# A change to a kernel

A Trainium2 kernel in Tile. Each change is traced through the code before it is run; then its result is given, and at the end why.

## The inputs

From the reference program:

~~~python
D_MODEL = 2048
BATCH = 1
SEQ = 512
DEPTH = 2
GRID_W = 64
CTX_LEN = 256
HEAD_DIM = 128
N_GROUPS = 4
GROUP_HEADS = D_MODEL // (N_GROUPS * HEAD_DIM)
GROUP_WIDTH = GROUP_HEADS * HEAD_DIM
MIX_WIDTH = N_GROUPS * GROUP_WIDTH
KV_HEADS = 2
KV_WIDTH = KV_HEADS * HEAD_DIM
DIFF_DIM = HEAD_DIM // 2
WINDOW = 128
Q_BLOCK = 128
NA_WIN_H = 8
NA_WIN_W = 16
NA_COL_BLOCK = 16
NA_KEY_COLS = NA_COL_BLOCK + NA_WIN_W
ROPE_THETA = 10000.0
EPS = 1e-6
NEG_INF = -1e30
IN_SIZES = (GROUP_WIDTH, GROUP_WIDTH, GROUP_WIDTH,
            GROUP_WIDTH, KV_WIDTH, KV_WIDTH,
            GROUP_WIDTH, GROUP_WIDTH, GROUP_WIDTH,
            GROUP_WIDTH, KV_WIDTH, KV_WIDTH,
            MIX_WIDTH)
IN_WIDTH = sum(IN_SIZES)
kernel_name = 'hybrid_parallel_group_dit_block'
_drawn_inputs = setup_inputs
def setup_inputs(seed: int = 0) -> dict:
    key = jax.random.key(seed)
    ks = jax.random.split(key, 20)
    f32 = jnp.float32
    nrm = lambda k, shape: jax.random.normal(k, shape, f32)
    return {
        'x': nrm(ks[0], (BATCH, SEQ, D_MODEL)),
        'c': nrm(ks[1], (BATCH, D_MODEL)),
        'ctx': nrm(ks[2], (BATCH, CTX_LEN, D_MODEL)),
        'c_ctx': nrm(ks[3], (D_MODEL,)),
        'w_mod': nrm(ks[4], (DEPTH, D_MODEL, 3 * D_MODEL)) * (0.5 * D_MODEL ** -0.5),
        'b_mod': nrm(ks[5], (DEPTH, 3 * D_MODEL)) * 0.02,
        'pre_norm_g': 1.0 + 0.02 * nrm(ks[6], (DEPTH, D_MODEL)),
        'w_in': nrm(ks[7], (DEPTH, D_MODEL, IN_WIDTH)) * D_MODEL ** -0.5,
        'diff_lambda_q1': nrm(ks[8], (DEPTH, DIFF_DIM)) * 0.1,
        'diff_lambda_k1': nrm(ks[9], (DEPTH, DIFF_DIM)) * 0.1,
        'diff_lambda_q2': nrm(ks[10], (DEPTH, DIFF_DIM)) * 0.1,
        'diff_lambda_k2': nrm(ks[11], (DEPTH, DIFF_DIM)) * 0.1,
        'diff_subln_g': 1.0 + 0.02 * nrm(ks[12], (DEPTH, HEAD_DIM)),
        'win_sink': nrm(ks[13], (DEPTH, GROUP_HEADS)) * 0.5,
        'na_rpb': nrm(ks[14], (DEPTH, GROUP_HEADS, 2 * NA_WIN_H - 1, 2 * NA_WIN_W - 1)) * 0.1,
        'qk_q_norm_g': 1.0 + 0.02 * nrm(ks[15], (DEPTH, HEAD_DIM)),
        'qk_k_norm_g': 1.0 + 0.02 * nrm(ks[16], (DEPTH, HEAD_DIM)),
        'w_out': nrm(ks[17], (DEPTH, MIX_WIDTH, D_MODEL)) * MIX_WIDTH ** -0.5,
        'post_norm_g': 1.0 + 0.02 * nrm(ks[18], (DEPTH, D_MODEL)),
    }
def setup_inputs(seed=0):
    import zlib
    import numpy as np
    out = dict(_drawn_inputs(seed))
    spreads = {}
    factors = {'pre_norm_g': 5.307,
     'diff_lambda_q1': 5.529,
     'diff_lambda_k1': 4.15,
     'diff_lambda_q2': 3.84,
     'diff_lambda_k2': 5.176,
     'diff_subln_g': 8.0,
     'win_sink': 8.0,
     'na_rpb': 8.0,
     'qk_q_norm_g': 8.0,
     'qk_k_norm_g': 8.0,
     'post_norm_g': 6.616}
    for name, (base, spread) in spreads.items():
        noise = np.random.default_rng([zlib.crc32(name.encode()), seed]).standard_normal(out[name].shape)
        drawn = base * np.exp(spread * noise) if base else spread * noise
        out[name] = __import__('jax').numpy.asarray(drawn.astype(out[name].dtype))
    for name, factor in factors.items():
        out[name] = (out[name] * factor).astype(out[name].dtype)
    return out
~~~

## The kernel

This version passes the check below. Parts that the changes do not touch are left out, as marked.

~~~python
import math
from contextlib import ExitStack
from itertools import zip_longest
import numpy as np
import concourse.bass as bass
import concourse.tile as tile
from concourse import mybir
F32 = mybir.dt.float32
F32R = mybir.dt.float32r
I32 = mybir.dt.int32
AF = mybir.ActivationFunctionType
ALU = mybir.AluOpType
AX = mybir.AxisListType.X
PSUM = bass.MemoryType.PSUM
P = 128
D = 2048
KT = 16
SEQ = 512
CTX = 256
TOK = SEQ + CTX
NT = SEQ // P
NC = CTX // P
DEPTH = 2
EPS = 1e-6
HSC = 128 ** -0.5
ASC = 64 ** -0.5
QA, KA, VA = 0, 4, 8
QB, KB, VB = 12, 16, 18
QC, KC, VC = 20, 24, 28
QD, KD, VD = 32, 36, 38
GATE = 40
HT = 384
ORDER = (1, 6, 2, 5, 7, 3, 4)
START = (1, 2, 6, 5, 7, 3, 4)
CHAIN = {1: 0, 2: 0, 6: 1, 5: 1, 3: 1, 7: 2, 4: 2}
FIRST, LAST = (1, 6, 7), (2, 3, 4)
RAWS = 6
def column(t):
    return (t // 2, (t % 2) * P) if t < NT else (t - NT, 2 * P)
def lat_of(x):
    return x[:, :, 0:2 * P]
def ctx_of(x):
    return x[:, :, 2 * P:HT]
class Lent:
    TAGS = {"mraw": ("wr", RAWS), "macc": ("wsum", 2)}
    def __init__(self, kernel):
        self.k = kernel
    def tile(self, shape, dtype, tag, bufs, name):
        if tag not in self.TAGS:
            return self.k.x3()
        tag, bufs = self.TAGS[tag]
        return self.k.wp.tile(shape, dtype, tag=tag, bufs=bufs, name=name)
def fit(ap, like):
    return ap.rearrange("p (h t) -> p h t", h=like.shape[1]) if len(like.shape) == 3 else ap
class Kernel:
    def __init__(self, tc, a):
        self.tc, self.nc, self.a = tc, tc.nc, a
    def later(self, n, fn):
        self.delayed.append([n, fn])
    def tick(self):
        due = [d for d in self.delayed if d[0] <= 0]
        self.delayed = [d for d in self.delayed if d[0] > 0]
        for d in self.delayed:
            d[0] -= 1
        for d in due:
            d[1]()
    def flush(self):
        while self.delayed:
            self.tick()
    def drive(self, slots, *sides):
        sides = [[x if isinstance(x, tuple) else (1, x) for x in side] for side in sides]
        total = [sum(w for w, _ in side) for side in sides]
        done, pos = [0] * len(sides), [0] * len(sides)
        for i, fn in enumerate(slots):
            fn()
            self.tick()
            for j, side in enumerate(sides):
                while done[j] < len(side) and (pos[j] * len(slots) < total[j] * (i + 1) or i == len(slots) - 1):
                    w, step = side[done[j]]
                    step()
# ... lines 81 to 89 stand in the diff
        self.lq.append((g, 0, (kind, key)))
        self.wq.append((kind, g, key))
    def weights_ahead(self):
        while self.wsplit < len(self.wq) and self.wsplit <= self.wpos + self.look:
            kind, g, key = self.wq[self.wsplit]
            if kind == "og" and not self.og_open:
                break
            if not (self.split_product(g, key) if kind == "st" else self.split_one(kind, g, key)):
                break
            self.wsplit += 1
        while self.load_one():
            pass
    def need(self, g, i):
        while i not in g:
            if not self.load_one():
                return False
        return True
    def retire(self, g, i):
        del g[i]
        self.live -= 1
    def new_pair(self):
        hi = self.wp.tile([P, 512], F32R, tag="wh", bufs=4, name="wh")
# ... lines 112 to 138 stand in the diff
                    self.sums(other)
        return True
    def split_one(self, kind, g, key):
        if not self.need(g, 0):
            return False
        raw = g[0]
        if kind == "og":
            l, s, k = key
            hi, lo = self.og[s, k] = self.og_tiles(s, k)
        else:
            hi, lo = self.new_pair()
        self.split(hi, lo, raw)
        self.retire(g, 0)
        return True
    def load_one(self):
        nc, a = self.nc, self.a
        if self.live >= self.raws or self.wload >= len(self.lq):
            return False
        g, i, (kind, key) = self.lq[self.wload]
        if kind == "og" and key not in self.stored:
# ... lines 159 to 166 stand in the diff
        else:
            l, s, k = key
            w0, w = ((0, SEQ), (SEQ, CTX))[s]
            raw = raw[:, 0:w]
            nc.sync.dma_start(raw, self.ogd[l, k, :, w0:w0 + w])
        g[i] = raw
        self.live += 1
        self.wload += 1
        return True
    def weight(self):
        self.weights_ahead()
        while self.wq[self.wpos][0] == "og":
            self.wpos += 1
            self.weights_ahead()
        w = self.ws.pop(self.wpos)
        self.wpos += 1
        return w
    def operand(self, n):
        o = (n - 1) * 8 * HT
        return [self.arena[:, o + i * 4 * HT:o + (i + 1) * 4 * HT].rearrange("p (j t) -> p j t", j=4) for i in (0, 1)]
    def og_tiles(self, s, k):
        n = self.order.index(k)
        o, w = (n * 1024, SEQ) if s == 0 else (n * 1024, CTX)
        if s and (n < 9 or n == KT - 1):
            o = KT * 1024 + min(n, 9) * 512
        return self.arena[:, o:o + w], self.arena[:, o + w:o + 2 * w]
    def bank(self, i, w=512):
        return self.ps[:, i, 0:w]
    def tbank(self):
        self.tb = (self.tb + 1) % len(self.tbanks)
        return self.ps[:, self.tbanks[self.tb], :]
    def small(self, shape):
        w = 1
        for s in shape[1:]:
            w *= s
        assert w <= 8
        t = self.sp.tile([P, 8], F32, tag="small", bufs=16, name="small")
        return t[:, :w]
    def split_to(self, dst, sl, src, scale=None):
        self.split(fit(dst["h"][:, sl], src), fit(dst["l"][:, sl], src), src, scale)
        dst["ready"] = dst.get("ready", 0) + sl.stop - sl.start
    def split_subs(self, dst, sl, src, scale=None):
        V, A = self.nc.vector, self.nc.scalar
        a, b = slice(0, 64), slice(64, P)
        def at(t, r):
            return fit(t[r, sl], src)
        if "d" not in dst:
            for t, r, o in ((dst["h"], a, b), (dst["l"], b, a)):
                A.activation(at(t, r), src[r], AF.Copy)
                V.tensor_sub(at(t, o), src[r], at(t, r).bitcast(F32))
        else:
            for t, lo, r, o in ((dst["h"], dst["l"], a, b), (dst["d"], dst["m"], b, a)):
                A.activation(at(t, r), src[r], AF.Copy, scale=scale)
                V.scalar_tensor_tensor(at(lo, r), src[r], scale, at(t, r).bitcast(F32), op0=ALU.mult, op1=ALU.subtract)
                A.activation(at(t, o), src[r], AF.Copy, scale=scale)
                A.activation(at(lo, o), at(lo, r).bitcast(F32), AF.Copy)
        dst["ready"] = dst.get("ready", 0) + sl.stop - sl.start
    def split(self, hi, lo, src, scale=None):
        nc = self.nc
        if scale is None:
            nc.scalar.activation(hi, src, AF.Copy)
            nc.vector.tensor_sub(lo, src, hi.bitcast(F32))
        else:
            nc.scalar.activation(hi, src, AF.Copy, scale=scale)
            nc.vector.scalar_tensor_tensor(lo, src, scale, hi.bitcast(F32), op0=ALU.mult, op1=ALU.subtract)
    def mm3(self, out, lh, ll, rh, rl, start, stop, parts=False):
        mm = self.nc.tensor.matmul
        mm(out, lh, rh, start=start, stop=False, skip_group_check=parts)
        mm(out, lh, rl, start=False, stop=False, skip_group_check=parts)
        return mm(out, ll, rh, start=False, stop=stop, skip_group_check=parts)
    def run(self):
        tc, nc, a = self.tc, self.nc, self.a
        with ExitStack() as es:
            base = self.base = es.enter_context(tc.tile_pool(name="base", bufs=1))
            self.wp = es.enter_context(tc.tile_pool(name="wp", bufs=1))
            self.cp = es.enter_context(tc.tile_pool(name="cp", bufs=1))
            self.sp = es.enter_context(tc.tile_pool(name="sp", bufs=1))
            self.dp = es.enter_context(tc.tile_pool(name="dp", bufs=1, space=bass.MemoryType.DRAM))
            psp = es.enter_context(tc.tile_pool(name="psp", bufs=1, space=PSUM))
            self.ps = psp.tile([P, 8, 512], F32, name="ps")
            self.delayed = []
            self.wq, self.lq, self.ws = [], [], {}
            self.wpos = self.wsplit = self.wload = self.live = 0
            self.og, self.stored = {}, set()
            self.raws, self.og_open, self.anchors = RAWS, False, [None, None]
# ... lines 252 to 285 left out
    def plan(self):
        self.units = []
        for kind, q0, k0, v0, g0 in (("A", QA, KA, VA, 0), ("D", QD, KD, VD, 12), ("B", QB, KB, VB, 4), ("C", QC, KC, VC, 8)):
            for h in range(4):
                kv = h if kind in "AC" else h // 2
                pairs = [(("k", k0 + kv), ("v", v0 + kv))] if kind in "AC" or h % 2 == 0 else []
                self.units.append((kind, h, g0 + h, pairs + [(("q", q0 + h), ("g", GATE + g0 + h))]))
        self.order = [u[2] for u in self.units]
        for l in range(DEPTH):
            pairs = [p for u in self.units for p in u[3]]
            for i, ((_, b1), (_, b2)) in enumerate(pairs):
                self.push_pair(l, 0, b1, b2, ORDER if i else START)
# ... lines 298 to 308 left out
    def mod_columns(self, l, kind, c4, ps):
# ... lines 310 to 312 left out
        ns = ps.shape[2]
        if kind == 2:
            t = self.small([P, ns, 4])
            cols = t.rearrange("p (s j) -> p s j", s=ns)
            for s in range(ns):
                nc.vector.tensor_add(cols[:, s], ps[:, :, s], bcol)
# ... lines 319 to 327 left out
        for s in range(ns):
            if kind == 0:
                nc.vector.tensor_add(self.mB[:, l, s, k], ps[:, :, s], bcol)
                continue
            t = self.small([P, 4])
            nc.vector.tensor_add(t, ps[:, :, s], bcol)
            nc.vector.scalar_tensor_tensor(self.mA[:, l, s, k], t, 1.0, self.preg[:, l, k], op0=ALU.add, op1=ALU.mult)
    def mod_steps(self, jobs):
# ... lines 336 to 345 left out
        def step(i):
# ... lines 347 to 354 left out
            raw = raws.pop(i)
            for acc, s in zip(accs[j], streams):
                col = self.sc[:, k, s:s + 1]
                if k == 0:
                    nc.vector.tensor_scalar(acc, raw, col, None, op0=ALU.mult)
                else:
                    nc.vector.scalar_tensor_tensor(acc, raw, col, acc, op0=ALU.mult, op1=ALU.add)
        out = []
        for i, (j, k) in enumerate(seq):
            out.append(lambda i=i: step(i))
# ... lines 365 to 367 left out
    def mod_finish(self, job, accs, fold=True):
        nc = self.nc
        l, kind, c4, streams = job
        ns = len(streams)
        if not fold or ns == 1:
            ps = self.tbank()
            for j in range(4):
                for i in range(ns):
                    nc.tensor.matmul(ps[:, ns * j + i:ns * j + i + 1], accs[i][:, j * P:(j + 1) * P], self.ones[:, 0:1], start=True, stop=True)
            self.mod_columns(l, kind, c4, ps[:, 0:4 * ns].rearrange("p (j s) -> p j s", s=ns))
# ... lines 378 to 385 left out
        def sums():
            ps = self.tbank()
            for j in range(4):
                nc.tensor.matmul(ps[:, ns * j:ns * j + ns], t[:, j * P:(j + 1) * P], col, start=True, stop=True)
            self.mod_columns(l, kind, c4, ps[:, 0:4 * ns].rearrange("p (j s) -> p j s", s=ns))
        self.later(2, sums)
    def heads_setup(self):
        nc, a, base = self.nc, self.a, self.base
        self.nlam = base.tile([P, DEPTH], F32, name="nlam")
        self.subg = base.tile([P, DEPTH], F32, name="subg")
        self.qg = base.tile([P, DEPTH], F32, name="qg")
        self.kg = base.tile([P, DEPTH], F32, name="kg")
        self.sink = base.tile([P, DEPTH, 8], F32, name="sink")
        nc.sync.dma_start(self.subg, a["subg"])
        nc.sync.dma_start(self.qg, a["qg"])
        nc.sync.dma_start(self.kg, a["kg"])
        nc.sync.dma_start(self.sink[:, :, 0:4], a["sink"].partition_broadcast(P))
        nc.vector.tensor_scalar(self.sink[:, :, 4:8], self.sink[:, :, 0:4], -1.0, None, op0=ALU.mult)
        with self.tc.tile_pool(name="lam", bufs=1, reuse_waits="tile") as lp:
            lt = lp.tile([P, 4, DEPTH, 64], F32, name="lt")
            pr = lp.tile([P, 2, DEPTH, 64], F32, name="pr")
            sm = lp.tile([P, 2, DEPTH], F32, name="sm")
            nc.sync.dma_start(lt, a["lam"].partition_broadcast(P))
            for i in range(2):
                nc.vector.tensor_mul(pr[:, i], lt[:, 2 * i], lt[:, 2 * i + 1])
            nc.vector.reduce_sum(sm, pr, axis=AX)
            nc.scalar.activation(sm, sm, AF.Exp)
            nc.vector.tensor_sub(self.nlam, sm[:, 1], sm[:, 0])
        for l in range(DEPTH):
            li = 0.8 - 0.6 * math.exp(-0.3 * l)
            nc.vector.tensor_scalar(self.nlam[:, l:l + 1], self.nlam[:, l:l + 1], li, None, op0=ALU.subtract)
            nc.vector.tensor_scalar(self.subg[:, l:l + 1], self.subg[:, l:l + 1], 0.5 * (1.0 - li), None, op0=ALU.mult)
    def rsqrt(self, r, x, then=None):
        V = self.nc.vector
        u = self.small(r.shape)
        def newton():
            V.tensor_mul(u, r, r)
            V.scalar_tensor_tensor(u, u, -0.5, x, op0=ALU.mult, op1=ALU.mult)
            V.scalar_tensor_tensor(r, u, 1.5, r, op0=ALU.add, op1=ALU.mult)
        V.tensor_scalar(r.bitcast(I32), x.bitcast(I32), 1, None, op0=ALU.logical_shift_right)
        V.tensor_scalar(r.bitcast(I32), r.bitcast(I32), -1.0, 1597463007.0, op0=ALU.mult, op1=ALU.add)
        if then is None:
            for _ in range(3):
                newton()
        else:
            for n in range(3):
                self.later(n, newton)
            self.later(2, then)
    def rstd_of(self, out, ss, n, eps=EPS, then=None):
        x = self.small(out.shape)
        self.nc.vector.tensor_scalar(x, ss, 1.0 / n, eps, op0=ALU.mult, op1=ALU.add)
        self.rsqrt(out, x, then)
    def context_n(self, k, tiles, t):
        nc = self.nc
        for i, ht in enumerate(tiles):
            nc.tensor.transpose(t[:, i * P:(i + 1) * P], ht[:, k * P:(k + 1) * P], self.ident)
        cn = self.op.tile([P, CTX], F32, tag="cn", bufs=3, name="cn")
        nc.scalar.activation(cn, t, AF.Copy)
        nc.sync.dma_start(self.cnd[k], cn)
    def token_n(self, l, k, tiles, n, t):
        nc = self.nc
        nc.sync.dma_start(ctx_of(n), self.cnd[k].rearrange("p (h t) -> p h t", h=2))
        for i, ht in enumerate(tiles):
            nc.tensor.transpose(t[:, i * P:(i + 1) * P], ht[:, k * P:(k + 1) * P], self.ident)
        for s, view, src in ((0, lat_of(n), fit(t, n)), (1, ctx_of(n), ctx_of(n))):
            nc.scalar.activation(view, src, AF.Identity, scale=self.mA[:, l, s, k:k + 1], bias=self.mB[:, l, s, k:k + 1])
    def token_half(self, l, k, tiles, h, n, t):
        nc = self.nc
        nc.sync.dma_start(n[:, 2 * P:HT], self.cnd[k, :, h * P:(h + 1) * P])
        for i in range(2):
            nc.tensor.transpose(t[:, i * P:(i + 1) * P], tiles[2 * h + i][:, k * P:(k + 1) * P], self.ident)
        for s, view, src in ((0, n[:, 0:2 * P], t[:, 0:2 * P]), (1, n[:, 2 * P:HT], n[:, 2 * P:HT])):
            nc.scalar.activation(view, src, AF.Identity, scale=self.mA[:, l, s, k:k + 1], bias=self.mB[:, l, s, k:k + 1])
    def token_sums(self, ns, ts, what):
        add = self.nc.vector
        def step(j):
            (b11, b12), (b21, b22) = ns[j], ns[4 + j]
            x, y = ts[j]
            if what == 1:
                add.tensor_sub(x, b12, b11)
                add.tensor_sub(y, b22, x)
# ... lines 467 to 473 stand in the diff
        def step(j):
            if n in (1, 2, 3):
# ... lines 476 to 482 stand in the diff
        out[6] += self.token_sums(ns, ts, 4)
        out[5] += self.token_sums(ns, ts, 3)
        return out
    def plain(self, j):
        o = j * 2 * TOK
        return [[self.arena[:, o + i * TOK + a:o + i * TOK + b] for i in (0, 1)] for a, b in ((0, SEQ), (SEQ, TOK))]
    def second(self, ns):
        def step(j):
            for (hi, lo), src in zip(self.plain(j), (lat_of(ns[j]), ctx_of(ns[j]))):
                self.split(fit(hi, src), fit(lo, src), src)
        return {n: [lambda j=j: step(j) for j in (2 * n - 2, 2 * n - 1)] for n in (1, 2, 3, 4)}
    def prologue(self):
        tc, nc, a = self.tc, self.nc, self.a
        self.stage = ExitStack()
        ph = self.ph = self.mp = self.stage.enter_context(tc.tile_pool(name="ph0", bufs=1, reuse_waits="tile"))
        raws, xs = {}, []
        seq = [(c4, kind, kk) for c4 in range(2) for kk in range(8) for kind in (1, 0)]
        self.np = 0
        def load(upto):
            while self.np < min(upto, len(seq)):
                c4, kind, kk = seq[self.np]
                raw = raws[seq[self.np]] = ph.tile([P, 2, 512], F32, tag="mr", bufs=5, name="mr")
                col0 = kind * D + c4 * 512
                nc.sync.dma_start(raw, a["w_mod"][0, kk * 256:(kk + 1) * 256, col0:col0 + 512].rearrange("(k p) c -> p k c", p=P))
                self.np += 1
        def load_x(k):
            x = ph.tile([P, 2, HT], F32, tag="x", bufs=KT, name="x")
            nc.sync.dma_start(lat_of(x), a["xt"][k, :, 0:SEQ].rearrange("p (h t) -> p h t", h=2))
            nc.sync.dma_start(ctx_of(x), a["xt"][k, :, SEQ:TOK].rearrange("p (h t) -> p h t", h=2))
            xs.append(x)
        load(4)
        tot = self.cp.tile([P, 2, HT], F32, tag="c", bufs=4, name="tot")
        def squares(k):
            if k == 0:
                nc.scalar.activation(tot, xs[k], AF.Square)
                return
            sq = self.cp.tile([P, 2, HT], F32, tag="c", bufs=4, name="sq")
            nc.scalar.activation(sq, xs[k], AF.Square)
            nc.vector.tensor_add(tot, tot, sq)
        def mods(c4, kk):
            for kind in (1, 0):
                for k in (2 * kk, 2 * kk + 1):
                    raw = raws[c4, kind, kk][:, k % 2]
                    nc.tensor.matmul(self.ps[0:2, 2 * c4 + 1 - kind, :], self.sc[:, k, :], raw, start=k == 0, stop=k == KT - 1)
            load(self.np + 2)
        def columns(c4):
            for kind in (1, 0):
                row = ph.tile([P, 512], F32, tag="mraw", bufs=3, name="row")[0:2]
                nc.scalar.activation(row, self.ps[0:2, 2 * c4 + 1 - kind, :], AF.Copy)
                ps = self.tbank()
                for j in range(4):
                    nc.tensor.transpose(ps[:, 2 * j:2 * j + 2], row[:, j * P:(j + 1) * P], self.ident[0:2, 0:2])
                self.mod_columns(0, kind, c4, ps[:, 0:8].rearrange("p (j s) -> p j s", s=2))
        def normalise():
            ss = self.bank(7, NT + NC)
            for h in range(2):
                for i in range(3):
                    nc.tensor.matmul(ss[:, 3 * h + i:3 * h + i + 1], tot[:, h, i * P:(i + 1) * P], self.ones[:, 0:1], start=True, stop=True)
            rs = self.sp.tile([P, NT + NC], F32, tag="prs", name="prs")
            self.rstd_of(rs, ss, D)
            out = []
            for h in range(2):
                dg = self.diag(rs[:, 3 * h:3 * h + 3], HT, lambda: ph.tile([P, 512], F32, tag="mraw", bufs=3, name="dg"))
                out.append(self.bcast(dg, self.bank((4, 7)[h])))
            return out
        def xhat(k):
            for h in range(2):
                nc.vector.tensor_mul(xs[k][:, h], xs[k][:, h], scales[h])
        def modulate(k):
            for s, view in enumerate((lat_of(xs[k]), ctx_of(xs[k]))):
                nc.scalar.activation(view, view, AF.Identity, scale=self.mA[:, 0, s, k:k + 1], bias=self.mB[:, 0, s, k:k + 1])
        self.tbanks, self.tb = [5, 6], 0
        for k in range(KT):
            load_x(k)
            squares(k)
            if k % 2:
                mods(0, k // 2)
        columns(0)
        scales = normalise()
        for kk in range(8):
            mods(1, kk)
            xhat(kk)
            if kk < 4:
                modulate(kk)
        columns(1)
        for k in range(4, 8):
            modulate(k)
        ns = [[x[:, 0], x[:, 1]] for x in xs[:8]]
        pairs = [ph.tile([P, 2, 512], F32, tag="mr", bufs=5, name="tt") for _ in range(4)]
        ts = [[t[:, 0, 0:HT], t[:, 1, 0:HT]] for t in pairs]
        for fn in self.token_sums(ns, ts, 1):
            fn()
        self.first, self.rest = self.reloads(ns, ts), []
        self.ns2 = xs[8:]
        late = [lambda k=k: xhat(k) for k in range(8, KT)]
        late += self.mod_steps([(0, kind, c, (0, 1)) for c in (2, 3) for kind in (1, 0)]) + [lambda: None] * 8
        late += [lambda k=k: modulate(k) for k in range(8, KT)]
        self.late = late + self.mod_steps([(1, 1, 3, (0, 1))])
    def next_layer(self, l, tiles, tail):
        op = self.op
        rows = [op.tile([P, D], F32, tag="h", bufs=4, name="n") for _ in range(2)]
        ns = [[rows[k // 5][:, k % 5 * HT:(k % 5 + 1) * HT]] for k in range(8)]
        first = [lambda k=k: self.token_half(l, k, tiles, 0, ns[k][0], self.bank(1 + k % 2)) for k in range(8)]
        for a, b in zip_longest(tail, [None] * 8 + first):
            for fn in (a, b):
                if fn is not None:
                    fn()
        more = [op.tile([P, D], F32, tag="h", bufs=4, name="n") for _ in range(2)]
        for k in range(8):
            ns[k].append(more[k // 5][:, k % 5 * HT:(k % 5 + 1) * HT])
        ts = [t[:, o * HT:(o + 1) * HT] for t in (rows[1], more[1]) for o in (3, 4)]
        ts += [op.tile([P, 512], F32, tag="gp", bufs=3, name="tt")[:, 0:HT] for _ in range(3)]
        ts.append(op.tile([P, HT], F32, tag="tt", name="tt"))
        ts = [ts[2 * j:2 * j + 2] for j in range(4)]
        self.rest = []
        for j in range(4):
            self.rest += [lambda k=k: self.token_half(l, k, tiles, 1, ns[k][1], self.bank((7, 3)[k // 4])) for k in (j, 4 + j)]
            self.rest.append(self.token_sums(ns, ts, 1)[j])
        self.first = self.reloads(ns, ts)
        self.ns2 = []
        def begin():
            t = [op.tile([P, D], F32, tag="h", bufs=4, name="n") for _ in range(4)]
            self.ns2 += [t[i // 2][:, (i % 2) * 2 * HT:(i % 2 + 1) * 2 * HT].rearrange("p (h t) -> p h t", h=2) for i in range(8)]
        late = self.mod_steps([(l, 0, 3, (0, 1))]) + [lambda: None] * 8 + [begin]
        self.late = late + [lambda i=i: self.token_n(l, 8 + i, tiles, self.ns2[i], self.bank((3, 4)[i % 2])) for i in range(8)]
    def pair_slots(self, l, n, i, order, hooks=None):
        nc = self.nc
        blocks = self.units[n][3][i]
        wide = l < DEPTH - 1 or blocks[0][0] == "k"
        w = HT if wide else 2 * P
        before, after = hooks or ({}, {})
        r = {}
        def slot(m, half):
            if half == 0:
                for fn in before.get(m, ()):
                    fn()
                r["w"] = self.weight()
            hi, lo = r["w"]
            th, tl = self.operand(m)
            out = self.bank(CHAIN[m], w)
            for j in (2 * half, 2 * half + 1):
                js = slice(j * P, (j + 1) * P)
                self.anchors[1] = self.mm3(out, hi[:, js], lo[:, js], th[:, j, 0:w], tl[:, j, 0:w], m in FIRST and j == 0, m in LAST and j == 3, True)
            if half:
                read(m, out)
                for fn in after.get(m, ()):
                    fn()
        def read(m, ps):
            V = nc.vector
            if m == 1:
                r["c"] = [self.cp.tile([P, 2, HT], F32, tag="c", bufs=4, name="c")[:, :, 0:w] for _ in blocks]
                r["s"] = self.cp.tile([P, HT], F32, tag="s", bufs=1, name="s")[:, 0:w]
                nc.scalar.activation(r["s"], ps, AF.Copy)
                return
            c1, c2 = r["c"]
            if m == 2:
# ... lines 639 to 645 stand in the diff
        return [lambda m=m, half=half: slot(m, half) for m in order for half in range(2)]
    def hold(self):
        if self.to_hold:
            l, b, w = self.to_hold.pop(0)
            c = self.cp.tile([P, 2, HT], F32, tag="c", bufs=4, name="c")[:, :, 0:w]
            self.nc.sync.dma_start(c, self.part[l, b, :, :, 0:w])
            self.held.append(c)
    def block_slots(self, l, n, what, b):
        with_ctx = l < DEPTH - 1 or what in "kv"
        done = self.take[n, what]
        r = {}
        def slot(c, j):
            if c == 0 and j == 0:
                self.lb ^= 1
                r["c"] = self.held.pop(0)
                self.hold()
            if j == 0:
                self.cur = self.weight()
            hi, lo = self.cur
            k = 4 * c + j
            js = slice(j * P, (j + 1) * P)
            (th, tl), _ = self.plain(k)
            self.mm3(self.bank(self.lb), hi[:, js], lo[:, js], th, tl, k == 0, k == 7)
            if k == 7:
                lat = lat_of(r["c"])
                self.nc.vector.tensor_add(lat, fit(self.bank(self.lb), lat), lat)
                done(r["c"], False)
            if j == 0:
                self.ctx_steps()
            if j == 3:
                self.pend = (hi, lo, c, r["c"], done) if with_ctx else None
        return [lambda c=c, j=j: slot(c, j) for c in range(2) for j in range(4)]
    def ctx_steps(self):
        if self.pend is None:
            return
        hi, lo, c, tile_c, done = self.pend
        out = self.bank(2, CTX)
        for j in range(4):
            k = 4 * c + j
            js = slice(j * P, (j + 1) * P)
            _, (th, tl) = self.plain(k)
            self.mm3(out, hi[:, js], lo[:, js], th, tl, k == 0, k == 7)
        if c == 1:
            ctx = ctx_of(tile_c)
            self.nc.vector.tensor_add(ctx, fit(out, ctx), ctx)
            done(tile_c, True)
    def x3(self):
        return self.ap.tile([P, SEQ], F32, tag="x3", bufs=3, name="x3")
    def pair(self, tag):
        return (self.ap.tile([P, TOK], F32R, tag=tag + "h", bufs=2, name=tag + "h"),
                self.ap.tile([P, TOK], F32R, tag=tag + "l", bufs=2, name=tag + "l"))
    def rope(self, x, sub, then):
        nc = self.nc
        t = self.ap.tile([P, 2, 512], F32, tag="rt", name="rt")
        cos, sin = self.cst[:, 0:512], self.cst[:, 512:1024]
        t1, t2 = t[:, 0], t[:, 1]
        hw = 32 if sub else 64
        pieces = [(o, i) for s in range(0, P, 2 * hw) for o, i in ((s, s + hw), (s + hw, s))]
        def turn(ps):
            for o, i in ps:
                nc.vector.tensor_mul(fit(t2[o:o + hw], x), x[i:i + hw], fit(sin[i:i + hw], x))
        def end():
            nc.vector.tensor_add(t1, t1, t2)
            self.later(2, lambda: then(t1))
        nc.vector.tensor_mul(fit(t1, x), x, fit(cos, x))
        n = 0
        for p in range(0, len(pieces), 2):
            self.later(n, lambda p=p: turn(pieces[p:p + 1]))
            self.later(n + 1, lambda p=p: turn(pieces[p + 1:p + 2]))
            n += 2
        self.later(n - 1, end)
    def perm(self, ap):
        return ap.rearrange("p (r b c) -> p r b c", r=8, b=4)
    def permb(self, ap):
        return ap.rearrange("p (b r c) -> p r b c", r=8, b=4)
    def qk_block(self, l, b, kind, is_q, dst):
        nc = self.nc
        with_ctx = l < DEPTH - 1 or not is_q
        ls, cs = slice(0, SEQ), slice(SEQ, TOK)
        sc = ((ASC if kind == "A" else HSC) if is_q else None)
# ... lines 726 to 731 left out
        def put(sl, src):
            (self.split_subs if kind == "A" else self.split_to)(dst, sl, src, sc)
# ... lines 734 to 749 left out
        def norm_part(c, sl, part):
# ... lines 751 to 763 left out
            def sums():
# ... lines 765 to 780 left out
            self.later(4, sums)
        return done
    def permuted(self, x, scale=1.0):
        out = self.x3()[:, 0:SEQ]
        for h in range(2):
            src = x[:, h].rearrange("p (r b c) -> p r b c", r=4, b=4)
            self.nc.scalar.activation(self.permb(out)[:, 4 * h:4 * h + 4], src, AF.Copy, scale=scale)
        return out
    def diag(self, cols, w, tile=None):
        nc, n = self.nc, w // P
        c = self.sp.tile([P, 2, 4], F32R, tag="dcol", bufs=4, name="dcol")
        self.split(c[:, 0, 0:n], c[:, 1, 0:n], cols)
        out = []
        for i in range(2):
# ... lines 795 to 797 left out
            out.append(dg)
        return out
    def bcast(self, dg, bank=None):
        bc = (self.tbank() if bank is None else bank)[:, 0:dg[0].shape[1]]
# ... lines 802 to 804 left out
    def v_block(self, l, b, kind, dst):
        nc = self.nc
        def done(c, ctx):
# ... lines 808 to 810 left out
            def turn(tiles):
                t = self.tbank()
                for i, n in enumerate(tiles):
                    h, o = column(n)
                    src = xp[:, n * P:(n + 1) * P] if xp is not None else c[:, h, o:o + P]
                    nc.tensor.transpose(t[:, i * P:(i + 1) * P], src, self.ident)
# ... lines 817 to 819 left out
    def g_block(self, l, b, dst):
        nc = self.nc
        def done(c, ctx):
# ... lines 823 to 827 left out
            nc.vector.scalar_tensor_tensor(g, g, 1.0, view, op0=ALU.add, op1=ALU.mult)
        return done
    def scores(self, q, k, t, band, sub=None):
        assert k["ready"] == TOK and q["ready"] >= (SEQ if t < NT else TOK)
        S = self.ps[:, 3:5, :].rearrange("p b c -> p (b c)")
        qs = slice(t * P, (t + 1) * P)
        def product(out, ks):
            if sub is None:
# ... lines 836 to 840 left out
        if band is not None:
            lo, hi = band
            product(S[:, 512 - (hi - lo) * P:512], slice(lo * P, hi * P))
# ... lines 844 to 848 left out
        return self.ap.tile([P, TOK], F32, tag="P", bufs=5, name="P")[:, 0:w]
    def softmax_steps(self, l, h, kind, st, t, band):
        nc = self.nc
        nb = 0 if band is None else (band[1] - band[0]) * P
        w = nb + CTX
        a0 = 512 - nb
        def sub(s):
# ... lines 856 to 858 left out
            Pt = st["P", t, s] = self.ptile(w)
            sums = st["sums"]
            nc.scalar.activation(Pt, S[:, a0:a0 + w], AF.Exp, bias=nm, scale=1.0, accum_out=sums[:, t, s:s + 1])
        def sub_end():
            sums = st["sums"]
            f = self.small([P, 1])
            nc.vector.reciprocal(f, sums[:, t, 1:2])
            nc.vector.scalar_tensor_tensor(f, f, sums[:, t, 0:1], self.nlam[:, l:l + 1], op0=ALU.mult, op1=ALU.mult)
            P0 = st["P", t] = st["P", t, 0]
            nc.vector.scalar_tensor_tensor(P0, st["P", t, 1], f, P0, op0=ALU.mult, op1=ALU.add)
        def whole():
            S = self.scores(st["q"], st["k"], t, band)
            sv = S[:, a0:a0 + w]
            if kind == "B" and band is not None:
# ... lines 873 to 881 left out
            elif kind == "C" and band is not None:
# ... lines 883 to 893 left out
            Pt = st["P", t] = self.ptile(w)
# ... lines 895 to 899 left out
        def whole_end():
            sm, Pt = st["sm", t], st["P", t]
            if kind == "B":
                nc.vector.tensor_scalar(sm, sm, st["es", t], 2.0, op0=ALU.add, op1=ALU.mult)
# ... lines 904 to 910 left out
    def value_steps(self, l, kind, st, tiles, bands):
# ... lines 912 to 917 left out
        def turn(kb):
# ... lines 919 to 921 left out
            for i, t in enumerate(use):
                nb = 0 if bands[t] is None else bands[t][1] - bands[t][0]
                c = (nb + kb - NT if kb >= NT else kb - bands[t][0]) * P
                nc.tensor.transpose(T[:, i * P:(i + 1) * P], st["P", t][:, c:c + P], self.ident)
            ph = self.ap.tile([P, 512], F32R, tag="PTh", bufs=2, name="PTh")[:, 0:w]
            pl = self.ap.tile([P, 512], F32R, tag="PTl", bufs=2, name="PTl")[:, 0:w]
            self.split(ph, pl, T[:, 0:w])
# ... lines 929 to 955 left out
        def sub_sums():
# ... lines 957 to 962 left out
            s0 = st["sums"][:, t0:t0 + nq, 0]
            nc.vector.scalar_tensor_tensor(u, s0, EPS, s0, op0=ALU.mult, op1=ALU.mult)
            nc.vector.scalar_tensor_tensor(u, ss, 1.0 / P, u, op0=ALU.mult, op1=ALU.add)
# ... lines 966 to 975 left out
    def head_steps(self, l, kind, h, gh, st):
# ... lines 977 to 984 left out
        if kind == "A":
            def first():
                st["sums"] = self.sp.tile([P, 6, 2], F32, tag="sums", bufs=3, name="sums")
            steps.append(first)
# ... lines 989 to 999 left out
        if kind == "C" and h < 3:
            steps.append((0, lambda: self.na_bias(l, h + 1)))
# ... lines 1002 to 1011 left out
        def finish():
            if gh == self.order[-1]:
                g = st["g"]["g"]
                for s, w0, w in ((0, 0, SEQ), (1, SEQ, CTX))[:2 if ctxq else 1]:
                    hi, lo = self.og[s, gh] = self.og_tiles(s, gh)
                    self.split(hi, lo, g[:, w0:w0 + w])
# ... lines 1018 to 1020 left out
            self.stored.add((l, 0, gh))
            self.stored.add((l, 1, gh))
        if kind == "A":
            st["end"] = end
        else:
            steps.append(finish)
        return steps
    def load_cst(self, name):
        self.cst = self.ap.tile([P, 1024], F32, tag="cst", name="cst")
        self.nc.sync.dma_start(self.cst.rearrange("p (i t) -> p i t", i=2), self.a[name].rearrange("i p t -> p i t"))
    def na_bias(self, l, h):
        nc, a = self.nc, self.a
        raw = self.x3()[:, 0:384].rearrange("p (r c) -> p r c", r=8)
        bias = self.cst = self.ap.tile([P, 1024], F32, tag="cst", name="cst")
        nc.sync.dma_start(bias[:, 0:896], a["cmask"])
        for r in range(8):
            nc.sync.dma_start(raw[r * 16:(r + 1) * 16], a["rpb"][l, h, :, 7 - r:15 - r, :])
        for o, b0, b1 in ((0, 0, 3), (384, 1, 3), (640, 0, 2)):
            n = b1 - b0
            dst = bias[:, o:o + n * P].rearrange("p (b r c) -> p b r c", b=n, r=8)
            src = raw.rearrange("p r (b c) -> p b r c", b=3)[:, b0:b1]
            nc.gpsimd.tensor_add(dst, dst, src)
    def unit_blocks(self, l, n, sts):
        kind, h, gh, pairs = self.units[n]
        st = sts[n] = {}
        if kind in "DB" and h % 2:
# ... lines 1047 to 1056 left out
    def layer(self, l):
        tc, nc, a = self.tc, self.nc, self.a
        pairs = [(n, i) for n, u in enumerate(self.units) for i in range(len(u[3]))]
        self.tbanks, self.tb = [5, 6], 0
        f = self.first
        before = {1: f[1] + f[2], 6: self.rest + f[6] + f[5], 5: f[7], 7: f[3], 3: f[4]}
        again = self.second(self.ns2)
        slots = []
        for p in pairs:
            hooks = (before, {}) if p == pairs[0] else ({}, again) if p == pairs[-1] else None
            slots.append(self.pair_slots(l, *p, START if p == pairs[0] else ORDER, hooks))
# ... lines 1068 to 1070 left out
        anchors = [i.ins for i in self.anchors]
        def behind(fn):
            with tc.issue_after(anchors[0]), tc.issue_after(anchors[1]):
# ... lines 1074 to 1085 left out
        self.held, self.lb, self.pend = [], 0, None
# ... lines 1087 to 1094 left out
        for n, (kind, h, gh, prs) in enumerate(self.units):
# ... lines 1096 to 1104 left out
            while steps and done < goal:
                now.append(steps.pop(0))
# ... lines 1107 to 1123 left out
    def out_phase(self, l):
# ... lines 1125 to 1130 left out
        def round_slots(s, ntok, cs, done=None, early=False):
# ... lines 1132 to 1157 left out
            slots = [lambda n=n, c=c: slot(n, c) for n in range(KT if done is None else KT - gs) for c in cs]
            if done is not None:
                slots.append(lambda: finish(cs[0], KT - gs, done))
            return slots, accs, gps
        def open_pass(s, ntok):
# ... lines 1163 to 1165 left out
            src = (a["x"] if l == 0 else self.h1) if s == 0 else a["ctx"]
            def load(i, c):
                cs = slice(c * 512, (c + 1) * 512)
                nc.sync.dma_start(hs[i][:, cs], src[i * P:(i + 1) * P, cs])
# ... lines 1170 to 1177 left out
        def tail(s, tiles, bufs, xeng):
# ... lines 1179 to 1181 left out
            for nm in ("s1", "rs", "s2", "r2"):
                r[nm] = self.sp.tile([P, 4], F32, tag="t" + nm, bufs=5, name=nm)[:, t0:t1]
            def start():
                nc.vector.reduce_sum(r["s1"], ss[:, t0:t1, :], axis=AX)
                self.rstd_of(r["rs"], r["s1"], D)
            sq = self.sp.tile([P, 4, 4], F32, tag="tsq", bufs=5, name="sq")
            def resid(i, c):
# ... lines 1189 to 1192 left out
                else:
                    nc.vector.scalar_tensor_tensor(hs[i][:, cs], zs[i][:, cs], r["rs"][:, i - t0:i - t0 + 1], hs[i][:, cs], op0=ALU.mult, op1=ALU.add)
# ... lines 1195 to 1200 left out
            def second():
                nc.vector.reduce_sum(r["s2"], sq[:, t0:t1, :], axis=AX)
                self.rstd_of(r["r2"], r["s2"], D)
            def xhat(i, c):
                cs = slice(c * 512, (c + 1) * 512)
                if xeng(i, c) is nc.scalar:
# ... lines 1207 to 1214 left out
        slots, accs, gps = round_slots(s, ntok, cs, early=True)
# ... lines 1216 to 1222 left out
        bufs, loads = open_pass(s, ntok)
# ... lines 1224 to 1236 left out
        slots, done = [], []
# ... lines 1238 to 1241 left out
        for r in rounds:
            def done(tiles):
                evac(tiles, (3,), *state["acc"], state["bufs"])
                todo = tail(0, tiles, state["bufs"], xeng)
# ... lines 1246 to 1252 left out
            if r == 3:
                state["acc"] = accs, gps
                slots.append(rs)
                continue
            end = rs[-1]
            def close(end=end, r=r, accs=accs, gps=gps):
                end()
                if state["bufs"] is None:
# ... lines 1261 to 1263 left out
            slots.append(rs[:-1] + [close])
# ... lines 1265 to 1290 left out
def _cmask():
    out = []
    c = np.arange(P) % 16
    for cb, b0, b1 in ((1, 0, 3), (0, 1, 3), (3, 0, 2)):
        qcol = cb * 16 + c
        st = np.clip(qcol - 8, 0, 48)
        key = np.arange((b1 - b0) * P)
        kcol = (cb - 1 + b0 + key // P) * 16 + key % 16
        ok = (kcol[None] >= st[:, None]) & (kcol[None] < st[:, None] + 16)
        out.append(np.where(ok, 0.0, -1e30))
    return np.concatenate(out, axis=1).astype(np.float32)
def _layout(i):
# ... lines 1303 to 1305 left out
    return {
# ... lines 1307 to 1313 left out
        "w_in": c(f["w_in"].reshape(DEPTH, KT, P, 56, P).transpose(0, 3, 2, 1, 4)),
# ... lines 1315 to 1342 left out
~~~

## The check

Each version is built for the chip and then run in the instruction-level simulator with its race detector on. The run must end, and the outputs must be finite and agree with the reference within bounds. A version can fail by a data race, a semaphore race, a deadlock, NaN or inf, wrong values, a read of memory that it has not written, or a refusal by the build. The simulator fills memory that was never written with NaN and refuses most reads of bytes that still belong to an earlier tile. Tile gives a tile its slot at its first write; tiles of one tag take their slots in the order in which the code first writes them, while other ready work may be reordered; a deadlock over slots is found when the kernel is built.

## Change 1, to the kernel above

~~~diff
--- before.py
+++ after.py
@@ -81,9 +81,9 @@
                     pos[j] += w
                     done[j] += 1
     def push_pair(self, l, s, b1, b2, order):
-        g = {"sums": False}
-        for i, (b, c) in enumerate(((b1, 2 * s), (b2, 2 * s), (b2, 2 * s + 1), (b1, 2 * s + 1))):
-            self.lq.append((g, i, ("in", (l, b, c))))
+        g = {"sums": False, "keys": [(l, b1, 2 * s), (l, b2, 2 * s), (l, b2, 2 * s + 1), (l, b1, 2 * s + 1)]}
+        for i, key in enumerate(g["keys"]):
+            self.lq.append((g, i, ("in", key)))
         self.wq += [("st", g, n) for n in order]
     def push_one(self, kind, key):
         g = {}
@@ -112,27 +112,39 @@
         lo = self.wp.tile([P, 512], F32R, tag="wl", bufs=4, name="wl")
         self.ws[self.wsplit] = hi, lo
         return hi, lo
+    def quarter(self, key):
+        l, b, c = key
+        return self.a["w_in"][l, b, :, 4 * c:4 * c + 4, :].rearrange("p k c -> p (k c)")
+    def add_quarter(self, t, key):
+        self.nc.gpsimd.dma_start(t, self.quarter(key), accum_op=ALU.add)
+    def first_sum(self, g):
+        if "s1" not in g:
+            g["s1"] = self.wp.tile([P, 512], F32, tag="wsum", bufs=2, name="s1")
+            self.nc.sync.dma_start(g["s1"], self.quarter(g["keys"][1]))
+            self.add_quarter(g["s1"], g["keys"][2])
     def sums(self, g):
         if g["sums"] or not all(self.need(g, i) for i in range(3)):
             return g["sums"]
-        add = self.nc.vector
-        g["s1"] = self.wp.tile([P, 512], F32, tag="wsum", bufs=2, name="s1")
+        self.first_sum(g)
         g["s2"] = self.wp.tile([P, 512], F32, tag="wsum", bufs=2, name="s2")
-        add.tensor_add(g["s1"], g[1], g[2])
-        add.tensor_sub(g["s2"], g["s1"], g[0])
-        add.tensor_sub(g[1], g[0], g[1])
+        self.nc.vector.tensor_add(g["s2"], g["s1"], g[0])
         g["sums"] = True
         return True
     def split_product(self, g, n):
         if not all(self.need(g, i) for i in {1: (0,), 2: (3,)}.get(n, ())) or not self.sums(g):
             return False
-        src = {1: 0, 6: "s2", 2: 3, 5: "s1", 7: 1, 3: 3, 4: 2}[n]
+        src = {1: 0, 6: "s2", 2: 3, 5: "s1", 7: 1, 3: "s2", 4: 2}[n]
         hi, lo = self.new_pair()
         self.split(hi, lo, g[src])
-        if n == 2:
-            self.nc.vector.tensor_sub(g[3], g[3], g["s2"])
+        if n == 6:
+            self.add_quarter(g["s2"], g["keys"][3])
         elif src in (0, 1, 2, 3):
             self.retire(g, src)
+        if n == 5:
+            for kind, other, m in self.wq[self.wsplit + 1:]:
+                if kind == "st" and other is not g:
+                    self.first_sum(other)
+                    break
         if n == 3:
             for kind, other, m in self.wq[self.wsplit + 2:self.wsplit + 3]:
                 if kind == "st":
@@ -159,8 +171,9 @@
             return False
         raw = self.wp.tile([P, 512], F32, tag="wr", bufs=RAWS, name="wr")
         if kind == "in":
-            l, b, c = key
-            nc.sync.dma_start(raw, a["w_in"][l, b, :, 4 * c:4 * c + 4, :].rearrange("p k c -> p (k c)"))
+            nc.sync.dma_start(raw, self.quarter(key))
+            if i == 1:
+                self.add_quarter(raw, g["keys"][0])
         elif kind == "out":
             l, k, c = key
             nc.sync.dma_start(raw, a["w_out"][l, k * P:(k + 1) * P, c * 512:(c + 1) * 512])
@@ -467,7 +480,7 @@
             elif what == 4:
                 add.tensor_sub(y, b21, y)
             else:
-                add.tensor_sub(x, b22, b12)
+                add.tensor_sub(x, b12, b22)
         return [lambda j=j: step(j) for j in range(4)]
     def reload(self, n, ns, ts):
         hi, lo = self.operand(n)
@@ -476,7 +489,7 @@
                 src = ns[j + (0 if n == 1 else 4)][int(n == 3)]
             else:
                 src = ts[j][{5: 0, 7: 0, 6: 1, 4: 1}[n]]
-            self.split(hi[:, j], lo[:, j], src)
+            self.split(hi[:, j], lo[:, j], src, -1.0 if n == 3 else None)
         return [lambda j=j: step(j) for j in range(4)]
     def reloads(self, ns, ts):
         out = {n: self.reload(n, ns, ts) for n in ORDER}
@@ -639,7 +652,11 @@
                 nc.scalar.activation(c1[:, 0], ps, AF.Copy)
             else:
                 c = {6: c2[:, 0], 4: c2[:, 0], 5: c2[:, 1], 7: c2[:, 1], 3: c1[:, 1]}[m]
-                self.anchors[0] = V.tensor_add(c, ps, c if m in (7, 4) else r["s"])
+                if m in (7, 4):
+                    self.anchors[0] = V.tensor_add(c, ps, c)
+                else:
+                    x, y = (r["s"], ps) if m == 3 else (ps, r["s"])
+                    self.anchors[0] = V.tensor_sub(c, x, y)
             if m in (3, 4):
                 c, (_, b) = (c1, blocks[0]) if m == 3 else (c2, blocks[1])
                 nc.sync.dma_start(self.part[l, b, :, :, 0:w], c)
~~~

### Trace

1. The diff, hunk by hunk.
 - `push_pair`: `g` gains `"keys"`, four (l, block, quarter) triples. The `lq` entries are unchanged.
 - New `quarter`, `add_quarter` (gpsimd DMA with `accum_op=ALU.add`) and `first_sum` (takes a `wsum` tile, bufs 2, loads keys[1], accumulates keys[2]).
 - `sums`: calls `first_sum`. `s2` becomes `s1 + g[0]`, and `g[1]` is no longer written.
 - `split_product`: n=3 reads `"s2"`. n=6 accumulates keys[3] into `s2`. n=2 now retires raw 3. n=5 looks ahead and calls `first_sum(other)`.
 - `load_one`: raw i=1 gets keys[0] accumulated (tag `wr`).
 - `token_sums`: what 3 flips sign.
 - `reload`: n=3 is split with scale -1.
 - `read`: adds become subtractions for m = 6, 5, 3 (banks 1 and `r["s"]`).

2. Algebra. Is the sign scheme consistent? Write a11=keys[0], a21=keys[1], a22=keys[2], a12=keys[3]. The old code had s1=a21+a22, s2=s1-a11, g1=a11-a21, s4=a12-s2. The new code has s1=a21+a22, s2=s1+a11, g1=a21+a11, s4=s2+a12. That is the old scheme with row 1 negated (a11→-a11, a12→-a12), where s3 and s4 would be -(a11+a21) and -(a12+s2). Product 7 puts the minus into `tensor_sub(x, b12, b22)`, and product 3 puts it into the scale of -1.0. Product 1 is positive a11·b11, so it is subtracted.

3. Reads against that. 
 - m=6: c2[:,0] = P6 - P1, the old U2 with P1 negated. 
 - m=5: bank 1 holds P6+P5, minus s. 
 - m=7: adds bank 2 onto c2[:,1], giving C22. 
 - m=4: adds P7+P4 onto c2[:,0], giving C21. 
 - m=3: bank 1 has P6+P5+P3, and minus P1 gives -C12. `x, y = (r["s"], ps)` gives s - ps = +C12. 
 - m=2: bank 0 has a11·b11 + a12·b21 = C11. 
 The values are right. Each subtraction has one PSUM input and one SBUF input, which is legal on VectorE.

4. Token timing. `x` is altered by what 3 after the operand of 5 has been split (`out[5] += ...`). Only 7 uses it afterwards, so the sign flip touches nothing else. `split` with scale -1: hi = Copy(-src), lo = (src·-1) - hi, both consistent.

5. Accumulating DMAs. Can the add land beside another access? Each `add_quarter` targets a Tile-tracked tile: after its sync load (`raw`, `s1`), or after the split of n=6 has read `s2`. Tile derives RAW, WAR and WAW waits from access history, so each waits for the earlier DMA or reader. The Trainium skill's page "DMA: Bandwidth & Descriptors" allows accumulate from GpSimd only and asks for a wait on the earlier DMA's semaphore. The issuer is gpsimd and Tile supplies the wait. Both sides are float32, so there is no cast.

6. Raw retirement. Order 1,6,2,5,7,3,4: retire 0 at n=1 (after `sums` has read `g[0]`), 3 at n=2, 1 at n=7, 2 at n=4. Each is retired once. `s4` no longer needs raw 3. In START, n=2 precedes 6; it only reads g[3]. `live` balances at four per pair.

7. `wsum` slots inside one layer. Pair A takes s1(A), s2(A). At n=5 of A, `first_sum(B)` runs after `self.split(hi, lo, g[src])` has read s1(A) for the last time, so s1(B) takes that slot. At n=3 of A, after the split that last reads s2(A), entry `wsplit + 2` is pair B's product 1 and `self.sums(other)` takes s2(B). Two slots suffice between neighbouring pairs.

8. The last pair of layer 0. What does the n=5 lookahead find there? The loop is `for kind, other, m in self.wq[self.wsplit + 1:]`, with no upper bound, and it skips everything that is not `"st"` with another `g`. `plan` runs `for l in range(DEPTH)` and pushes `push_pair(l, 0, ...)` for both layers, so `wq` already holds layer 1's pairs behind layer 0's single, "og" and out weights. `first_sum` needs no raw and no `need`, so nothing stops it. s1 of layer 1's first pair is therefore first written while layer 0's last pair is being split.

9. Was this so before? The only old lookahead was `wq[wsplit + 2:wsplit + 3]` at n=3, guarded by `kind == "st"`. For the last pair of layer 0 that entry is a non-pair weight, since `block_slots` consumes single weights after the pairs. So both `wsum` slots were free through layer 0's second half. Now one of them is held by s1(layer 1).

10. Who else uses `wsum` in that stretch? `Lent.TAGS = {"mraw": ("wr", RAWS), "macc": ("wsum", 2)}`; any tag outside the table goes to `self.k.x3()`, which is in the attention pool `ap`. So `Lent` serves modulation steps run during attention, and their accumulators take `wsum`. The call that installs it is among the omitted lines, but the jobs it must serve can be bounded: the prologue covers (0,1/0,·) and (1,1,3), and `next_layer` covers (l,0,3). The gates (0,2,c) and the other layer-1 scale and shift jobs have to be made in layer 0's later phases. They need both streams, since context is live there.

11. Trace of such a job with two streams. `for acc, s in zip(accs[j], streams)` keeps two accumulators alive over k = 0..15, both read in `mod_finish`. First writes on tag `wsum` run in code order: s1(layer 1 pair 0), acc0, acc1, ..., s2(layer 1 pair 0). Slot 0 goes to s1; slot 1 goes to acc0 once s2 of the last pair has been read at n=3. acc1 needs a third slot.

12. Can s1(layer 1) be released first? Its readers are `tensor_add(g["s2"], g["s1"], g[0])` and the split at n=5. The first writes s2, also tag `wsum`, whose first write comes after acc1's. The second needs `wh`/`wl` tiles behind those of products 1 and 6, and product 6 reads s2. So s1 waits on s2, s2 waits behind acc1, and acc1 waits on a slot. acc0 cannot leave either, as its final fold needs all 16 raws, and each raw keeps its `wr` slot (6 in all) until acc1's work has read it too. The cycle closes on every schedule.

13. Could single-accumulator jobs escape? With one stream, one free slot would be enough. That would require every lent job to be one-stream, which step 10 speaks against for layer 0; the bufs of 2 in `TAGS` matches two accumulators.

14. Remaining place: layer 1's last pair finds no later `"st"`, so the loop ends harmlessly. SBUF does not grow.

15. Weighing. The arithmetic, retirement and DMA ordering hold. The unbounded lookahead at n=5 pins one of two `wsum` slots across layer 0's attention and output, while the lent modulation accumulators need both. This is a slot cycle that the build should report. The residual doubt is the omitted line that uses `Lent`. The forecast is a deadlock.

Verdict before the run: it deadlocks (chance of passing: 12 in 100).

### Result

The version deadlocked.

~~~text
DeadlockException: Deadlock detected!
Tile cst_10734 (needed by I-10735, InstDMACopy from kernel.py::1052) is waiting for a slot of tag 'cst' (without tag= or offset=, a tile's tag is its name) of pool 'att0' (bufs=1); all of that tag's slots are held by cst_7009.
Tile macc_7932 (needed by I-7934, InstTensorScalarPtr from kernel.py::372) is waiting for a slot of tag 'wsum' of pool 'wp' (bufs=2); all of that tag's slots are held by macc_7931, s1_4784.
Tile wr_8238 (needed by I-8239, InstDMACopy from kernel.py::174) is waiting for a slot of tag 'wr' (without tag= or offset=, a tile's tag is its name) of pool 'wp' (bufs=6); all of that tag's slots are held by mraw_7925, mraw_7927, mraw_7929, mraw_8006, mraw_8080, mraw_8160.
Tile c_9030 (needed by I-9031, InstDMACopy from kernel.py::668) is waiting for a slot of tag 'c' (without tag= or offset=, a tile's tag is its name) of pool 'cp' (bufs=4); all of that tag's slots are held by c_8387, c_8574, c_8705, c_8885.
If the tiles on a line above must be live at the same time, raise bufs= for their tag or give some of them another tag.
  line 1356, in kernel: with _tile.TileContext(nc) as tc:
~~~

## Trying a fix

Steps 8 and 12 found it: s1_4784 is the lookahead's early sum and macc_7931 the first accumulator, so macc_7932 lacks a third `wsum` slot. In both orders the next pair starts four entries after product 5; the lookahead must inspect only that entry.

~~~diff
--- before.py
+++ after.py
@@ -142,5 +142,5 @@
             self.retire(g, src)
         if n == 5:
-            for kind, other, m in self.wq[self.wsplit + 1:]:
+            for kind, other, m in self.wq[self.wsplit + 4:self.wsplit + 5]:
                 if kind == "st" and other is not g:
                     self.first_sum(other)
~~~

Products 7, 3 and 4 follow 5 in `ORDER` and `START`, so offset 4 still starts the neighbouring pair's sum early. After a layer's last pair that entry is likely a single weight, leaving both `wsum` slots for the accumulators. No tile is added. The remaining risk is a race or wrong value in the accumulating transfers, hidden until now because the build stopped; the traced signs and dependencies make that less likely. Chance of passing: 83 in 100.

The patched version passed the check.

The run confirms that the slot cycle is gone and that nothing hidden behind it fails the check; the patched version was not run on a chip. The patch cures the fault. It keeps the early first sum between neighbouring pairs and gives it up only across the layer boundary. That the entry behind a layer's last pair is a single weight was guessed, as "likely" says, from left-out lines.

## Why change 1 failed

The rule, from the check text: tiles of one tag are first written in code order. A slot is freed only after its tile's last use, so a deadlock follows when every slot of a tag is held by a tile whose last use waits, directly or behind other first writes, for a later tile of that tag. Before the change, `s1` was taken only in `sums`, together with `s2`, and the only lookahead to another pair's sums was the single entry `self.wq[self.wsplit + 2:self.wsplit + 3]`.

On a chip. The build stops while the instructions are being ordered, so no program exists and nothing reaches a chip.

The trace in hindsight. Step 8 decided it, and steps 11 and 12 carried it to the message. The message settles what step 10 inferred from left-out lines, that `Lent` accumulators use `wsum` in attention, and step 13's doubt: two distinct accumulators are wanted while the early sum is held. Step 11's slot assignment matches the holders. Step 12's claim about acc0's fold rests on left-out lines of `mod_steps` and `mod_finish`. Steps 2 to 6 found the signs, raw retirement and accumulating DMAs sound; the patched version keeps those lines, and its simulator run raised nothing against them.

To carry over. When a prefetch takes a slot of a shared tag, check how far its queue search can reach, and whether other tiles of that tag are first written before the prefetched tile's last use, with too few slots left for them.
